# A change to a kernel

A Trainium2 kernel in raw Bass. Each change is traced through the code before it is run; then its result is given, and at the end why.

## The inputs

From the reference program:

~~~python
D_MODEL = 2048
BATCH = 1
SEQ = 256
DEPTH = 1
GRID_W = 64
CTX_LEN = 256
F32 = jnp.float32
N_BRANCH = 4
RMS_EPS = 1e-6
CONV_DIM = 512
CONV_WIDTH = 31
LN_EPS = 1e-5
SSD_HEADS = 12
SSD_HEAD_DIM = 64
SSD_DIM = SSD_HEADS * SSD_HEAD_DIM
SSD_GROUPS = 4
SSD_STATE = 128
SSD_CONV = 5
SSD_CHUNK = 128
SSD_XBC = SSD_DIM + 2 * SSD_GROUPS * SSD_STATE
SSD_IN = SSD_DIM + SSD_XBC + 2 * SSD_HEADS
FOURIER_GROUPS = 4
FOURIER_GROUP_DIM = 128
FOURIER_DIM = FOURIER_GROUPS * FOURIER_GROUP_DIM
RWKV_HEADS = 8
RWKV_HEAD_DIM = 64
RWKV_DIM = RWKV_HEADS * RWKV_HEAD_DIM
DECAY_LORA = 64
ICL_LORA = 64
GATE_LORA = 128
GN_EPS = 64e-5
RWKV_IN = 3 * RWKV_DIM + 2 * DECAY_LORA + ICL_LORA + GATE_LORA
RWKV_OFFSETS = [RWKV_DIM, 2 * RWKV_DIM, 3 * RWKV_DIM, 3 * RWKV_DIM + DECAY_LORA, 3 * RWKV_DIM + 2 * DECAY_LORA, 3 * RWKV_DIM + 2 * DECAY_LORA + ICL_LORA]
REC_IN = SSD_IN + RWKV_IN
IN_DIM = REC_IN + 2 * CONV_DIM + FOURIER_DIM + N_BRANCH * D_MODEL
D_FF = 4 * D_MODEL
def setup_inputs(seed=0):
    out = dict(first_inputs(seed))
    for name, value in second_inputs(seed + 1).items():
        if name != "x":
            out[name + "_2"] = value
    return out
def setup_inputs(seed=0):
    import zlib
    import numpy as np
    out = dict(_drawn_inputs(seed))
    spreads = {}
    factors = {'rwkv_k_k': 3.94,
     'b_ada_2': 8.0,
     'g_mix_2': 7.969,
     'b_f_2': 3.07,
     'pool_scale_2': 8.0,
     'lru_conv_b_2': 200.0,
     'lru_wa_2': 6.148,
     'lru_ba_2': 200.0,
     'lru_bi_2': 200.0,
     'lru_lambda_2': 2.819,
     'g_ffn_2': 7.356,
     'ffn_conv_b_2': 53.02}
    for name, (base, spread) in spreads.items():
        noise = np.random.default_rng([zlib.crc32(name.encode()), seed]).standard_normal(out[name].shape)
        drawn = base * np.exp(spread * noise) if base else spread * noise
        out[name] = __import__('jax').numpy.asarray(drawn.astype(out[name].dtype))
    for name, factor in factors.items():
        out[name] = (out[name] * factor).astype(out[name].dtype)
    return out
~~~

## The kernel

This version passes the check below. Parts that the changes do not touch are left out, as marked.

~~~python
from contextlib import ExitStack
import numpy as np
import concourse.bass as bass
from concourse import mybir
ALU = mybir.AluOpType
ACT = mybir.ActivationFunctionType
AX = mybir.AxisListType
F32 = mybir.dt.float32
F32R = mybir.dt.float32r
P = 128
D = 2048
T = 256
KT = D // P
# ... lines 14 to 21 left out
RW_H, RW_N, RW_DIM = 8, 64, 512
RW_C = 64
LORA, GATE_LORA = 64, 128
RW_IN = 3 * RW_DIM + 3 * LORA + GATE_LORA
# ... lines 26 to 43 left out
SLOTS = 4
G_SLOTS = 2
UNIT = KT * P
# ... lines 47 to 72 left out
SMALLS, SMALL_N = offsets([("w_aldt", KT * 88), ("w2", RW_DIM), ("a2", RW_DIM), ("g2", RW_DIM)])
SMALLS2, SMALL2_N = offsets([("wf", KT * 32), ("pool_w", 4 * P), ("lru_wa", 4 * P), ("lru_wi", 4 * P)])
def shape_constants():
# ... lines 76 to 102 left out
    both = np.stack([np.cos(w), -np.sin(w)])
# ... lines 104 to 112 left out
        self.eng, self.sem, self.n = eng, sem, 0
# ... lines 114 to 119 left out
class Banks:
    def __init__(self, full, free):
        self.full, self.free, self.used = full, free, [0] * len(full)
    def take(self, bank, n=1):
        first = self.used[bank]
        self.used[bank] += n
        return bank, first
def branch_kernel(nc, x_t, ctx_t, vecs, consts, smalls, smalls2, c_rows, mod_u, mod_r, ada_r, conv_u, ssd_u, rw_u, gate_u, bo_u, wo_u,
                  mlp_u, in2_u, out2_u, ffn_u, down2_u, out_t):
    ctx = ExitStack()
    with ctx:
        def sb(name, shape):
            return ctx.enter_context(nc.sbuf_tensor(name, shape, F32))
        def sem(name):
            return ctx.enter_context(nc.semaphore(name))
# ... lines 135 to 144 left out
        rows_buf, c_row = rows4[:, 0:G_SLOTS, :], rows4[:, G_SLOTS:, :]
# ... lines 146 to 151 left out
        WORK = (nc.sbuf_bytes_remaining // 4) // 8 * 8 - 8
        work, work_parts = sb_and_parts("work", [P, WORK])
        ps = ctx.enter_context(nc.psum_tensor("ps", [P, 8, 512], F32))
# ... lines 155 to 162 left out
        def w(at, n, **kw):
            v = work[:, at:at + n]
            assert at + n <= WORK, (at, n, WORK)
            if kw:
                names = list(kw)
                v = v.rearrange("p (" + " ".join(names) + " z) -> p " + " ".join(names) + " z", **kw)
            return v
# ... lines 170 to 175 left out
        w_ready = [sem(f"w_ready{s}") for s in range(SLOTS)]
        w_used = sem("w_used")
        bk = Banks([sem(f"bank_full{b}") for b in range(8)], [sem(f"bank_free{b}") for b in range(8)])
# ... lines 179 to 185 left out
        def emptied(use, ins):
            ins.then_inc(bk.free[use[0]], 1)
        def evacuated(eng, use):
            eng.wait_ge(bk.free[use[0]], use[1] + 1)
        def acquire(pe, use, it=None, k=0):
            if it is not None:
                pe.wait_ge(bk.free[use[0]], it * k + use[1])
            elif use[1] > 0:
                pe.wait_ge(bk.free[use[0]], use[1])
        def unit_done(eng, u, it=0, k=0):
            eng.wait_ge(w_used, u + 1 + (it * k if k else 0))
        units = [0]
        def segment(n):
            at = units[0]
            units[0] += n
            return at
        def slot(n):
            return ring[:, n % SLOTS, :]
        def fetch(sp, src, at, n, size=UNIT):
            def one(j, it, wait):
                u = at + j
                if wait:
                    sp.wait_ge(w_used, u - SLOTS + 1 + (4 * it if it is not None else 0))
                i = j if it is None else j + 4 * it
                sp.dma_start(slot(u)[:, 0:size], src[i][:, 0:size]).then_inc(w_ready[u % SLOTS], 16)
            first = 0
            if at < SLOTS:
                for j in range(SLOTS):
                    one(j, None, False)
                first = SLOTS
            if n - first >= 8:
                rounds = (n - first) // 4
                with sp.Fori(0, rounds) as it:
                    for j in range(4):
                        one(first + j, it, True)
                first += 4 * rounds
            for j in range(first, n):
                one(j, None, True)
        def unit_ready(pe, u, it=0):
            pe.wait_ge(w_ready[u % SLOTS], 16 * (u // SLOTS + 1) + 16 * it)
        def wtile(u, kt):
            return slot(u)[:, kt * P:(kt + 1) * P]
# ... lines 228 to 243 left out
        def mod_block(pe, b):
            use = block_use(b)
            acquire(pe, use)
            for q in range(4):
# ... lines 248 to 252 left out
                mm.then_inc(w_used, 1)
# ... lines 254 to 265 left out
        def fetch_rows(pool, src, first, n):
            with pool.Fori(0, n // G_SLOTS) as it:
                for j in range(G_SLOTS):
                    pool.wait_ge(row_free, it * G_SLOTS + (first + j + 1))
                    pool.dma_start(rows_buf[:, j, :], src[it * G_SLOTS + j]).then_inc(rows_ready[j], 16)
        def column(dve, dst, bias, row, tile, k, it=None, step=0):
            j = tile % G_SLOTS
            off = it * step if it is not None else 0
            dve.wait_ge(rows_ready[j], off * 16 // G_SLOTS + 16 * (tile // G_SLOTS + 1) if it is None else
# ... lines 275 to 285 left out
        class Mod:
            def sync(sp):
                fetch(sp, mod_u, seg_mod0, 32)
            def scalar(act, own):
# ... lines 290 to 294 left out
                act.activation(csT[:, :, :].rearrange("p k c -> p (k c)"), vec("c"), ACT.Sigmoid).then_inc(c_sig, 1)
            def vector(dve, own):
                dve.sem_inc(row_free, G_SLOTS)
                dve.sem_inc(col_done, G_SLOTS)
# ... lines 299 to 318 left out
        class Norm0:
            def scalar(act, own):
# ... lines 321 to 339 left out
                act.activation(rows_buf[:, :, :], c_row[:, :, :], ACT.Sigmoid).then_inc(c_row_sig, 1)
# ... lines 341 to 351 left out
            def vector(dve, own):
# ... lines 353 to 355 left out
                for b in range(BLOCKS):
# ... lines 357 to 362 left out
                    if b >= BLOCKS // 2:
                        dve.sem_inc(mods0, 1)
# ... lines 365 to 374 left out
                dve.tensor_tensor(c_row[:, :, :], c_row[:, :, :], rows_buf[:, :, :], ALU.mult).then_inc(c_row_silu, 1)
        def shift_block(act, b):
            act.wait_ge(mods0, b + 1 - BLOCKS // 2)
            act.wait_ge(h_scaled, 8 * (b - BLOCKS // 2 + 1))
            for c in range(2):
# ... lines 380 to 386 stand in the diff
                    acquire(pe, uses[o], it, k)
# ... lines 388 to 393 stand in the diff
            return hT[:, kt, :]
        def pair(b):
            return [ps[:, b, 0:T], ps[:, b, T:]]
        seg_cf = segment(12)
        cf_use = [bk.take(n % 2) for n in range(6)]
# ... lines 399 to 423 left out
        class ConvFft:
            def sync(sp):
                fetch(sp, conv_u, seg_cf, 12)
            def tensor(pe, own):
# ... lines 428 to 437 left out
                for g in range(FT):
# ... lines 439 to 442 left out
                    for i in range(2):
                        for l in range(TT):
                            at = (i * TT + l) * T
                            mm = pe.matmul(ps[:, b, g % 2 * T:(g % 2 + 1) * T], z1[:, g, l, i * P:(i + 1) * P],
# ... lines 447 to 452 stand in the diff
                acquire(pe, use)
                for t in range(CT):
                    mm = pe.matmul(ps[:, 7, 0:T], kc("ones"), src[:, t, :], start=t == 0, stop=t == CT - 1)
                mm.then_inc(bk.full[7], 1)
            def scalar(act, own):
                for n in range(6):
                    unit_done(act, seg_cf + 2 * n + 1)
                    i = n % 2 * 2
                    dst, f = ((sgT, ACT.Sigmoid), (valT, ACT.Copy), (ufT, ACT.Copy))[n // 2]
# ... lines 462 to 537 left out
        seg_ssd = segment(20)
        ssd_uses = [[bk.take(n % 2)] for n in range(3)] + [[bk.take(0), bk.take(1)] for _ in range(5)] + \
# ... lines 540 to 543 left out
        pad_zero, pad_in, conv5, silu5, a_ready, sp_abs, sp_e, sp_u, sp_ln, dt_done = (sem(n) for n in (
# ... lines 545 to 550 left out
        class SsdIn:
            def sync(sp):
                fetch(sp, ssd_u, seg_ssd, 20)
# ... lines 554 to 556 left out
            def tensor(pe, own):
# ... lines 558 to 562 left out
                mm.then_inc(bk.full[3], 1)
# ... lines 564 to 570 stand in the diff
                        for a in range(NT):
# ... lines 572 to 579 stand in the diff
                    at = a * 2 * H2
                    pe.matmul(ps[:, 4, at:at + SSD_H], kc("upto"), a_s[:, a, 0:SSD_H], start=True, stop=True)
# ... lines 582 to 587 stand in the diff
                    for g in range(SSD_G):
# ... lines 589 to 598 left out
            def scalar(act, own):
# ... lines 600 to 609 left out
                for n in range(3, 10):
                    unit_done(act, seg_ssd + 2 * n + 1)
                    for o in range(2):
                        t = 2 * (n - 3) + o
                        r = t % 2
                        if t == 0:
                            act.wait_ge(pad_zero, 1)
# ... lines 617 to 650 left out
            def vector(dve, own):
# ... lines 652 to 661 left out
                dve.sem_inc(pad_zero, 1)
# ... lines 663 to 715 left out
        use_st = [[(bk.take(3 + 2 * d), bk.take(4 + 2 * d)) for d in range(2)] for _ in range(3)]
        use_l, use_y, use_off, use_yt = {}, {}, {}, {}
        for a in range(TT):
            for q in range(3):
                for d in range(2):
                    use_l[a, q, d] = bk.take((7, 3)[d])
            use_y[a] = (bk.take(4), bk.take(5))
            for d in range(2):
                use_off[a, d] = (bk.take(6), bk.take(7))
            use_yt[a] = (bk.take(3), bk.take(4))
        use_ssdvar = bk.take(5)
        xdd_ready, st_ready, m_ready, y_ready, yz_ready, ysq, ssd_ready = (sem(n) for n in (
# ... lines 728 to 738 stand in the diff
                            acquire(pe, use)
# ... lines 740 to 743 left out
                for a in range(TT):
                    for q in range(3):
                        for d in range(2):
# ... lines 747 to 750 left out
                            for h in range(4):
                                col = d * SSD_H + 4 * q + h
# ... lines 753 to 758 stand in the diff
                        if h % 8 == 0:
                            acquire(pe, use_y[a][h // 8])
# ... lines 761 to 766 stand in the diff
                            use = use_off[a, d][h]
                            acquire(pe, use)
                            for g in range(2):
                                gg = 2 * h + g
# ... lines 771 to 776 stand in the diff
                        if n % 4 == 0:
                            acquire(pe, use)
# ... lines 779 to 784 stand in the diff
                    mm = pe.matmul(ps[:, 5, 0:T], kc("ones"), ssq[:, n, :], start=n == 0, stop=n == ST - 1)
                mm.then_inc(bk.full[5], 1)
            def scalar(act, own):
                act.wait_ge(exps_ready, 3)
                n = 0
                for a in range(TT):
                    for q in range(3):
                        for d in range(2):
# ... lines 793 to 796 left out
                            for h in range(4):
                                col = d * SSD_H + 4 * q + h
                                ins = act.activation(lq[:, d, h * P:(h + 1) * P], ps[:, use[0], h * P:(h + 1) * P], ACT.Exp,
# ... lines 800 to 809 stand in the diff
                own.settle()
                for n in use_tr:
                    evacuated(dve, n)
                for n in range(3):
# ... lines 814 to 821 left out
                    for d in range(2):
                        a = ORDER[d][n][0]
                        first = (0, 1)[d]
# ... lines 825 to 841 left out
                        dve.sem_inc(st_ready, 1)
                for a in range(TT):
# ... lines 844 to 882 left out
                    dve.sem_inc(y_ready, 1)
# ... lines 884 to 890 left out
                    dve.sem_inc(yz_ready, 1)
# ... lines 892 to 919 left out
        seg_rw = segment(14)
        rw_uses = [[bk.take(n % 2)] for n in range(2)] + [[bk.take(0), bk.take(1)] for _ in range(5)]
        rot = [0]
        def aux():
            rot[0] += 1
            return bk.take(3 + rot[0] % 5)
        use_vt = [aux() for _ in range(NT)]
        use_a = [aux() for _ in range(RT)]
# ... lines 928 to 935 stand in the diff
            if t < RT:
# ... lines 937 to 940 left out
                return vT[:, t - 2 * RT, :]
# ... lines 942 to 948 stand in the diff
                    outs = [ps[:, 0, :], ps[:, 1, :]] if both else pair(n % 2)
                    gemm_pair(pe, seg_rw + 2 * n, both_rhs if both else main_rhs, outs, rw_uses[n])
                for a in range(NT):
                    pe.wait_ge(shifted, 3 * RT)
# ... lines 953 to 956 left out
                pe.wait_ge(al_ready, 1)
# ... lines 958 to 961 left out
                pe.wait_ge(gl_ready, 1)
# ... lines 963 to 969 left out
                fill(pe, 12)
                for j in range(RT):
                    pe.wait_ge(kk_sq, j + 1)
                    acquire(pe, use_kk[j])
                    pe.matmul(ps[:, use_kk[j][0], :], kc("blk"), sq_r[:, j % 2, :], start=True, stop=True).then_inc(bk.full[use_kk[j][0]], 1)
                fill(pe, 12)
                for j in range(RT):
# ... lines 977 to 979 left out
                    pe.wait_ge(rk_ready, j + 1)
                    mm = pe.matmul(ps[:, use[0], j % 2 * T:(j % 2 + 1) * T], kc("blk"), rk_t[:, j, :], start=True, stop=True)
# ... lines 982 to 988 stand in the diff
                    pad = rpads[0:rows, t % 2]
                    if t >= 2:
                        act.wait_ge(shifted, t - 1)
                    if t < 14:
                        unit_done(act, seg_rw + 2 * n + 1)
# ... lines 994 to 999 left out
                    if ctx_too:
                        ins.then_inc(rpad_in, 1)
# ... lines 1002 to 1004 left out
                    else:
                        ins.then_inc(rpad_in, 1)
                act.wait_ge(shifted, 13)
                act.activation(lora_t, lora_t, ACT.Tanh).then_inc(lora_ready, 1)
                act.wait_ge(shifted, 14)
                act.activation(gl_r, gl_r, ACT.Sigmoid).then_inc(gl_ready, 1)
# ... lines 1011 to 1019 left out
                for j in range(RT):
                    act.wait_ge(kk_raw, j + 1)
                    if j >= 2:
                        full(act, use_kk[j - 2])
                    act.activation(sq_r[:, j % 2, :].rearrange("p (c t) -> p c t", c=2), kkT(j), ACT.Square).then_inc(kk_sq, 1)
                for j in range(RT):
                    full(act, use_kk[j])
                    if j == 1:
                        act.wait_ge(rk_ready, RT)
                    if j >= 2:
                        act.wait_ge(kk_ready, j - 1)
                    emptied(use_kk[j], act.activation((rt_r, t1_r)[j % 2], ps[:, use_kk[j][0], :], ACT.Sqrt, bias=eps(EPS_KK)))
            def vector(dve, own):
# ... lines 1033 to 1039 stand in the diff
                    rows = P if t < 14 else LORA
# ... lines 1041 to 1046 left out
                    if pads_in:
                        dve.wait_ge(rpad_in, pads_in)
# ... lines 1049 to 1054 left out
                    if t:
                        dve.wait_ge(shifted, t)
# ... lines 1057 to 1060 left out
                    dve.scalar_tensor_tensor(dst, tmp, vec("mu", t, t + 1)[0:rows], mid, ALU.mult, ALU.add).then_inc(shifted, 1)
                    first_columns(dve, 1 if n < 2 else 3 if n < 6 else 0)
                dve.wait_ge(shifted, R_TILES)
                dve.sem_inc(al_ready, 1)
                for j in range(RT):
                    own.step(dve.tensor_scalar(kkT(j), kT[:, j, :].rearrange("p (c t) -> p c t", c=2), vec("k_k", j, j + 1), None, ALU.mult))
                    own.settle()
                    dve.sem_inc(kk_raw, 1)
# ... lines 1069 to 1075 left out
                for j in range(RT):
                    dve.scalar_tensor_tensor(rk_t[:, j, :], rT[:, j, :], vec("r_k", j, j + 1), kT[:, j, 0:T], ALU.mult, ALU.mult).then_inc(rk_ready, 1)
                for j in range(RT):
# ... lines 1079 to 1082 left out
                    dve.tensor_tensor(kkT(j), kkT(j), rt.rearrange("p (c t) -> p c t", c=2), ALU.mult).then_inc(kk_ready, 1)
                    dve.wait_ge(kk_ready, j + 1)
# ... lines 1085 to 1091 left out
                dve.sem_inc(prep_ready, 1)
        CH = T // RW_C
        UN, UC = 4 * P, 4 * RW_C
        def d_mem(d):
# ... lines 1096 to 1099 left out
            free = WORK - SMALL_N + SMALLS["a2"][0]
# ... lines 1101 to 1104 left out
        assert G0 + 2304 + 2 * BIG_N <= WORK - SMALL_N + SMALLS["w2"][0]
# ... lines 1106 to 1147 stand in the diff
        rounds = []
# ... lines 1149 to 1199 left out
        def dir_cols(v, d):
# ... lines 1201 to 1213 stand in the diff
                    j, half = ROUNDS[r]
# ... lines 1215 to 1220 left out
                fill(pe, 24)
                pe.wait_ge(prep_ready, 1)
                for r, (j, half) in enumerate(ROUNDS):
# ... lines 1224 to 1226 left out
                    def products(uses, left, right):
                        for h in range(2):
                            acquire(pe, uses[h])
                        for i, (d, a) in enumerate(UNITS):
                            for odd in range(2):
                                for h in range(2):
                                    mm = pe.matmul(ps[hrows(odd), uses[h][0], blk(i)], MEM[d][0][left][hrows(h), chunk(a, odd)],
                                                   MEM[d][0][right][hrows(h), chunk(a, odd)], start=True, stop=True)
                                    if i == len(UNITS) - 1 and odd == 1:
                                        mm.then_inc(bk.full[uses[h][0]], 1)
# ... lines 1237 to 1243 left out
                    def half_squares(use, left, right, s, flip):
                        acquire(pe, use)
                        for i, (d, a) in enumerate(UNITS):
                            for odd in range(2):
                                rows = hrows(odd)
# ... lines 1249 to 1255 stand in the diff
                    products(u["m"], 0, 1)
                    for d in range(2):
# ... lines 1258 to 1260 left out
                        for a in range(TT):
# ... lines 1262 to 1268 stand in the diff
                            pe.wait_ge(rsem["q_ready"][h], 5 * r + n + 1)
                            if n == 0:
                                pe.wait_ge(rsem["t_init"][h], 2 * r + 2)
                            else:
# ... lines 1273 to 1286 stand in the diff
                        mm = pe.transpose(ps[:, use[0], blk4(i)], MEM[d][0][0][:, blk4(a)], kc("ident"))
# ... lines 1288 to 1360 left out
                    fill(pe, 3)
                    for odd in range(2):
# ... lines 1363 to 1369 stand in the diff
                            i = TT * d + c // 2
# ... lines 1371 to 1396 left out
            def scalar(act, own):
# ... lines 1398 to 1413 left out
                act.wait_ge(prep_ready, 1)
                for r, (j, half) in enumerate(ROUNDS):
                    u = rounds[r]
                    if r:
                        last = rounds[r - 1]
# ... lines 1419 to 1457 left out
            def vector(dve, own):
# ... lines 1459 to 1469 left out
                for r, (j, half) in enumerate(ROUNDS):
                    u = rounds[r]
                    if half:
                        for d in range(2):
                            own.step(dve.memset(MEM[d][2][:, 0, :], 0.0))
                            own.settle()
                            dve.sem_inc(rsem["s_zero"][d], 1)
# ... lines 1477 to 1643 left out
        seg_merge = segment(4 * PAIRS2)
# ... lines 1645 to 1665 left out
        def unit_high(u):
            if u >= MERGE_END:
                return w_high[:, u % SLOTS, :]
            if u % SLOTS == 2:
                return w_high[:, 2, :]
            if u % SLOTS == 3:
                return work_parts[:, H0:H0 + UNIT]
            i = u % SLOTS
            if u < seg_merge + SLOTS:
# ... lines 1675 to 1677 left out
        class Merge:
            def sync(sp):
                for p in range(PAIRS2):
                    for n in range(2):
# ... lines 1682 to 1690 stand in the diff
                    if p:
                        sp.wait_ge(bk.full[6], use_bo[3][1] + p)
                    else:
                        for h in range(2):
                            full(sp, rounds[-1]["y"][h])
                    sp.dma_start(bo_buf.rearrange("p k n -> p (k n)"), bo_u[p]).then_inc(bo_ready, 16)
# ... lines 1697 to 1703 stand in the diff
                fill(pe, 2 * FILLS * KT - fills_read[0])
                for p in range(PAIRS2):
                    for n in range(2):
                        use = gate_use(p, n)
                        acquire(pe, use)
                        for o in range(2):
                            u = merge_unit(p, n, o)
                            pe.wait_ge(w_split, u - SPLIT0 + 1)
                            for kt in range(KT):
                                if u == seg_merge and kt % 4 == 0:
                                    pe.wait_ge(h_split, kt // 4 + 1)
                                columns = slice(kt * P, (kt + 1) * P)
                                high, low = unit_high(u)[:, columns], ring_parts[:, u % SLOTS, columns]
# ... lines 1717 to 1720 left out
                            mm.then_inc(w_used, 1)
# ... lines 1722 to 1740 left out
            def scalar(act, own):
# ... lines 1742 to 1749 left out
                fill_gates(act, FILLS - 1, FILLS)
                for p in range(PAIRS2):
                    act.wait_ge(merged, p)
                    for n, b in enumerate(GATED):
                        for o in range(2):
                            u = merge_unit(p, n, o)
                            if u == seg_merge + 1:
# ... lines 1757 to 1759 left out
                        unit_done(act, merge_unit(p, n, 1))
                        emptied(gate_use(p, n), act.activation(gates[:, b, :], ps[:, n, :], ACT.Sigmoid))
                        if p == 0 and n == 0:
                            RwOut.scalar_out(act, own)
# ... lines 1764 to 1770 stand in the diff
                pool.dma_start(xT[:, :, :], x_t).then_inc(x_again, 16)
            def vector(dve, own):
                RwOut.vector_sums(dve, own)
                rest_unit(dve, seg_merge)
                unit_done(dve, seg_merge - 1)
# ... lines 1776 to 1778 left out
                for n in range(1, AHEAD_DVE):
                    rest_unit(dve, seg_merge + n)
                RwOut.vector_scaled(dve, own)
                m_pairs = m_all.rearrange("p (j o) t -> p j o t", o=2)
                for p in range(PAIRS2):
# ... lines 1784 to 1839 left out
        class Rms:
# ... lines 1841 to 1848 left out
            def tensor(self, pe):
                acquire(pe, self.use)
                for kt in range(KT):
                    if kt % self.step == 0:
                        pe.wait_ge(nsq, self.first + kt // self.step + 1)
                    mm = pe.matmul(ps[:, self.use[0], 0:T], kc("ones"), self.squares[:, kt, :], start=kt == 0, stop=kt == KT - 1)
                mm.then_inc(bk.full[self.use[0]], 1)
            def scalar(self, act, squared=False):
                if not squared:
                    for n in range(NPAIR):
                        self.ready(act, n)
                        both = slice(2 * n, 2 * n + 2)
                        act.activation(self.squares[:, both, :], self.src[:, both, :], ACT.Square).then_inc(nsq, 1)
# ... lines 1862 to 1892 left out
        def round_unit(act, u, off=0, size=UNIT):
            act.wait_ge(w_ready[u % SLOTS], 16 * (u // SLOTS + 1) + off * (16 // SLOTS))
            act.activation(unit_high(u)[:, 0:size], slot(u)[:, 0:size], ACT.Copy).then_inc(hi_done, 1)
# ... lines 1896 to 1904 left out
        def unit_products(pe, u, use, x, off=0, it=None, k=0, kts=KT, split=None, ready=None):
            both, top, low_half = x
# ... lines 1907 to 1922 left out
            mm.then_inc(w_used, 1)
# ... lines 1924 to 1950 left out
        class Mix:
            def sync(sp):
                fetch(sp, wo_u, seg_wo, KT)
                sp.wait_ge(merged, PAIRS2)
                sp.dma_start(smallw2, smalls2).then_inc(smalls2_in, 16)
# ... lines 1956 to 1972 left out
            def vector(dve, own):
                dve.wait_ge(merged, PAIRS2)
# ... lines 1975 to 1999 left out
        class Mlp:
            def sync(sp):
                fetch(sp, mlp_u, seg_mlp, QUARTERS * 2 * KT)
# ... lines 2003 to 2023 left out
            def vector(dve, own):
# ... lines 2025 to 2027 left out
                dve.sem_inc(act_split, 2)
                dve.sem_inc(late_free, 1)
                dve.sem_inc(late_done, 1)
# ... lines 2031 to 2066 left out
            def sync(sp):
                fetch(sp, in2_u, seg_in2, 36)
# ... lines 2069 to 2397 left out
        class Ffn2:
            def sync(sp):
                fetch(sp, out2_u, seg_out2, KT)
                first = 0
                for n, tiles in enumerate(PARTS2):
                    fetch(sp, ffn_u[2 * first:2 * (first + tiles)], seg_ffn[n], 2 * tiles)
                    fetch(sp, down2_u[KT * n:KT * (n + 1)], seg_dn[n], KT, size=tiles * P)
                    first += tiles
                for n in range(0, KT, 4):
                    sp.wait_ge(out_done, n + 4)
                    sp.dma_start(out_t[:, n:n + 4, :], y3[:, n:n + 4, :]).then_inc(x_in, 16)
                sp.wait_ge(x_in, 32 + KT // 4 * 16)
# ... lines 2410 to 2427 left out
            def scalar(act, own):
# ... lines 2429 to 2435 left out
                first = 0
                for n, tiles in enumerate(PARTS2):
# ... lines 2438 to 2455 left out
                    act.wait_ge(gmul, first + tiles)
# ... lines 2457 to 2465 left out
            def vector(dve, own):
# ... lines 2467 to 2481 left out
                dve.sem_inc(gpad_zero, 1)
# ... lines 2483 to 2485 left out
                dve.sem_inc(gact, 2)
                dve.wait_ge(nadd, 3 * KT)
                own.settle()
                first = 0
                for n, tiles in enumerate(PARTS2):
                    def multiply(at, r):
                        dve.wait_ge(gsilu, at + 1)
                        dve.wait_ge(bk.free[1], at - first + (use_ffn[n][1][1] + 1))
# ... lines 2494 to 2537 left out
                    rest_hidden(first + tiles - 1, tiles - 1, 1)
# ... lines 2539 to 2541 left out
                    first += tiles
# ... lines 2543 to 2548 left out
        with nc.Block() as block:
            @block.sync
            def _(sp):
# ... lines 2552 to 2557 stand in the diff
                Mix.sync(sp)
# ... lines 2559 to 2562 left out
            def _(pe):
# ... lines 2564 to 2566 left out
                ConvFft.tensor(pe, own)
                SsdIn.tensor(pe, own)
                SsdScan.tensor(pe, own)
# ... lines 2570 to 2634 left out
def lay_out(i):
# ... lines 2636 to 2690 left out
    first = 0
# ... lines 2692 to 2694 left out
    return dict(
# ... lines 2696 to 2700 left out
        rw_u=by_units(np.concatenate([w_in[:, rw:rw + lo + 2 * LORA], w_in[:, rw + lo + 3 * LORA:rw + RW_IN]], 1)),
        gate_u=by_units(gates), bo_u=by_units(bo, 2 * P), wo_u=by_units(i["w_o"][0]), mlp_u=mlp,
# ... lines 2703 to 2715 left out
~~~

## The check

Each version is built for the chip and then run in the instruction-level simulator with its race detector on. The run must end, and the outputs must be finite and agree with the reference within bounds. A version can fail by a data race, a semaphore race, a deadlock, NaN or inf, wrong values, a read of memory that it has not written, or a refusal by the build. The simulator fills memory that was never written with NaN and refuses most reads of bytes that still belong to an earlier tile.

## Change 1, to the kernel above

~~~diff
--- before.py
+++ after.py
@@ -380,7 +380,7 @@
                 for kt in range(block_tile(b), block_tile(b) + 4):
                     act.activation(hT[:, kt, c * T:(c + 1) * T], hT[:, kt, c * T:(c + 1) * T], ACT.Identity,
                                    bias=modT[:, kt, c:c + 1]).then_inc(h_ready, 1)
-        def gemm_pair(pe, u, rhs, outs, uses, it=None, k=0, step=0):
+        def gemm_pair(pe, u, rhs, outs, uses, it=None, k=0, step=0, between=None):
             for o in range(2):
                 unit_ready(pe, u + o, it * (step // SLOTS) if it is not None else 0)
                 if o < len(uses):
@@ -388,6 +388,8 @@
                 for kt in range(KT):
                     mm = pe.matmul(outs[o], wtile(u + o, kt), rhs(kt), start=kt == 0, stop=kt == KT - 1)
                 mm.then_inc(w_used, 1)
+                if between is not None and o == 0:
+                    between(pe)
         def main_rhs(kt):
             return hT[:, kt, 0:T]
         def both_rhs(kt):
@@ -447,6 +449,8 @@
                                            kc("dft_l", at, at + T), start=i + l == 0, stop=i + l == TT)
                     if g % 2:
                         mm.then_inc(bk.full[b], 1)
+            def tensor_mean(pe):
+                ConvFft.tensor_norm(pe, 0)
             def tensor_norm(pe, n):
                 s, src, use = ((conv_steps, cacc, use_mu), (conv_sq, csq, use_var))[n]
                 pe.wait_ge(s, 1)
@@ -564,7 +568,8 @@
                 for n in range(10):
                     both = 3 <= n < 8
                     outs = [ps[:, 0, :], ps[:, 1, :]] if both else pair(ssd_uses[n][0][0])
-                    gemm_pair(pe, seg_ssd + 2 * n, both_rhs if both else main_rhs, outs, ssd_uses[n])
+                    gemm_pair(pe, seg_ssd + 2 * n, both_rhs if both else main_rhs, outs, ssd_uses[n],
+                              between=ConvFft.tensor_mean if n == 1 else None)
                     if n == 2:
                         evacuated(pe, use_al)
                         acquire(pe, use_dt)
@@ -572,8 +577,9 @@
                             mm = pe.matmul(ps[:, 4, a * H2:(a + 1) * H2], al_dt_raw[LORA:, a * P:(a + 1) * P],
                                            kc("ident", LORA, LORA + H2)[LORA:LORA + H2], start=True, stop=True)
                         mm.then_inc(bk.full[4], 1)
-                    if n < 2:
-                        ConvFft.tensor_norm(pe, n)
+                    if n == 1:
+                        ConvFft.tensor_norm(pe, 1)
+                fill(pe, 16)
                 pe.wait_ge(a_ready, 1)
                 acquire(pe, use_cs)
                 for a in range(NT):
@@ -582,6 +588,7 @@
                     pe.matmul(ps[:, 4, at + SSD_H:at + H2], kc("from"), a_s[:, a, SSD_H:], start=True, stop=True)
                     mm = pe.matmul(ps[:, 4, at + H2:at + 2 * H2], kc("ones"), a_s[:, a, :], start=True, stop=True)
                 mm.then_inc(bk.full[4], 1)
+                fill(pe, 17)
                 pe.wait_ge(silu5, XT_TILES)
                 for a in range(TT):
                     acquire(pe, use_cb[a])
@@ -728,11 +735,60 @@
             "xdd_ready", "st_ready", "m_ready", "y_ready", "yz_ready", "ysq", "ssd_ready"))
         srt = w(E0, T)
         ssq = w(S0 + 5632, ST * T, a=ST)
+        PAIRS2 = KT // 2
+        FILLS, SSD_FILLS = 2 * PAIRS2, 3
+        FILL_PREP, FILL_ROUND, FILL_EARLY = 48, 44, 31
+        seg_ssd_fill = segment(2 * SSD_FILLS)
+        use_fill = [bk.take(k) for k in range(SSD_FILLS)]
+        fill_gate, fill_stored = sem("fill_gate"), [sem(f"fill_stored{n}") for n in range(2)]
+        gate_kept = nc.dram_tensor("gate_kept", (FILLS, P, 2 * T), F32, kind="Internal").ap()
+        fills_read = [0]
+        def stage(k):
+            if k < SSD_FILLS:
+                return w(WORK - SMALL_N + k % 2 * 2 * T, 2 * T)
+            return rows_buf[:, 0, k % 2 * 2 * T:(k % 2 + 1) * 2 * T]
+        def fill_unit(k, o):
+            return seg_ssd_fill + 2 * k + o if k < SSD_FILLS else seg_fill + 2 * (k - SSD_FILLS) + o
+        def fetch_fill(sp, k):
+            for o in range(2):
+                u = fill_unit(k, o)
+                sp.wait_ge(w_used, u - SLOTS + 1)
+                sp.dma_start(slot(u), gate_u[2 * k + o]).then_inc(w_ready[u % SLOTS], 16)
+        def fill(pe, n):
+            for i in range(fills_read[0], fills_read[0] + n):
+                k, o, kt = i // (2 * KT), i // KT % 2, i % KT
+                u = fill_unit(k, o)
+                if kt == 0:
+                    unit_ready(pe, u)
+                    if o == 0:
+                        acquire(pe, use_fill[k])
+                mm = pe.matmul(ps[:, use_fill[k][0], o * T:(o + 1) * T], wtile(u, kt), main_rhs(kt), start=kt == 0, stop=kt == KT - 1)
+                if kt == KT - 1:
+                    mm.then_inc(w_used, 1)
+            fills_read[0] += n
+        def fills_by(r):
+            return min(FILLS - 1, SSD_FILLS + (FILL_PREP + FILL_ROUND * r + FILL_EARLY) // (2 * KT)) if r >= 0 else SSD_FILLS
+        def fill_gates(act, first, last):
+            for k in range(first, last):
+                unit_done(act, fill_unit(k, 1))
+                if k >= 2:
+                    act.wait_ge(fill_stored[k % 2], 16 * (k // 2))
+                emptied(use_fill[k], act.activation(stage(k), ps[:, use_fill[k][0], :], ACT.Sigmoid))
+                evacuated(act, use_fill[k])
+                act.sem_inc(fill_gate, 1)
+        def keep_gate(sp, k):
+            sp.wait_ge(fill_gate, k + 1)
+            sp.dma_start(gate_kept[k], stage(k)).then_inc(fill_stored[k % 2], 16)
         class SsdScan:
+            def sync(sp):
+                for k in range(SSD_FILLS):
+                    fetch_fill(sp, k)
+                keep_gate(sp, 0)
             def tensor(pe, own):
                 for n in range(3):
                     for d in range(2):
                         a = ORDER[d][n][0]
+                        fill(pe, 3)
                         pe.wait_ge(xdd_ready, 2 * n + d + 1)
                         for h in range(2):
                             use = use_st[n][d][h]
@@ -753,6 +809,7 @@
                                 mm = pe.matmul(ps[:, use[0], h * P:(h + 1) * P], a_s[:, a, col:col + 1].to_broadcast([P, P]),
                                                kc(("upto", "from")[d]), start=False, stop=h == 3)
                             mm.then_inc(bk.full[use[0]], 1)
+                        fill(pe, 3)
                     for h in range(SSD_H):
                         pe.wait_ge(m_ready, a * SSD_H + h + 1)
                         b, at = 4 + h // 8, h % 8 * SSD_P
@@ -761,6 +818,7 @@
                         mm = pe.matmul(ps[:, b, at:at + SSD_P], mh[:, h, :], xs_tok[:, a, h * SSD_P:(h + 1) * SSD_P], start=True, stop=True)
                         if h in (7, SSD_H - 1):
                             mm.then_inc(bk.full[b], 1)
+                    fill(pe, 4)
                     for d in range(2):
                         pe.wait_ge(st_ready, 6)
                         for h in range(2):
@@ -771,6 +829,7 @@
                                 mm = pe.matmul(ps[:, use[0], g * 192:(g + 1) * 192], cT[:, gg, a * P:(a + 1) * P],
                                                st_s[:, d, a, gg * 192:(gg + 1) * 192], start=True, stop=True)
                             mm.then_inc(bk.full[use[0]], 1)
+                    fill(pe, 6 + a)
                     pe.wait_ge(y_ready, a + 1)
                     for n in range(ST):
                         use = use_yt[a][n // 4]
@@ -779,6 +838,7 @@
                         mm = pe.transpose(ps[:, use[0], n % 4 * P:(n % 4 + 1) * P], y_s[:, n * P:(n + 1) * P], kc("ident"))
                         if n in (3, ST - 1):
                             mm.then_inc(bk.full[use[0]], 1)
+                fill(pe, 2 * KT * SSD_FILLS - fills_read[0])
                 pe.wait_ge(ysq, 1)
                 acquire(pe, use_ssdvar)
                 for n in range(ST):
@@ -800,10 +860,12 @@
                                                      bias=ncs_s[:, a, col:col + 1])
                             emptied(use, ins)
                             n += 1
+                    fill_gates(act, a, a + 1)
                 act.wait_ge(yz_ready, 2)
                 act.activation(flat(ssq), flat(zT), ACT.Square).then_inc(ysq, 1)
                 full(act, use_ssdvar)
                 emptied(use_ssdvar, act.activation(srt, ps[:, 5, 0:T], ACT.Sqrt, bias=eps(EPS_RMS), scale=1.0 / SSD_DIM))
+                fill_gates(act, SSD_FILLS - 1, SSD_FILLS)
             def vector(dve, own):
                 dve.wait_ge(exps_ready, 4)
                 own.step(dve.tensor_tensor(wdec_s, wdec_s, dt_s, ALU.mult))
@@ -928,8 +990,8 @@
         use_g = [aux() for _ in range(2)]
         use_kk = [aux() for _ in range(RT)]
         use_bonus = [aux() for _ in range(2)]
-        rpad_zero, rpad_in, shifted, lora_ready, al_ready, gl_ready, kk_raw, kk_sq, kk_ready, rk_ready, prep_ready = (sem(n) for n in (
-            "rpad_zero", "rpad_in", "shifted", "lora_ready", "al_ready", "gl_ready", "kk_raw", "kk_sq", "kk_ready", "rk_ready",
+        rpad_in, shifted, lora_ready, al_ready, gl_ready, kk_raw, kk_sq, kk_ready, rk_ready, prep_ready = (sem(n) for n in (
+            "rpad_in", "shifted", "lora_ready", "al_ready", "gl_ready", "kk_raw", "kk_sq", "kk_ready", "rk_ready",
             "prep_ready"))
         R_TILES = 15
         def shift_dst(t):
@@ -942,7 +1004,10 @@
             return (lora_t, gl_r, al_raw)[t - 3 * RT]
         class RwIn:
             def sync(sp):
-                fetch(sp, rw_u, seg_rw, 14)
+                fetch(sp, rw_u[0:4], seg_rw, 4)
+                for k in range(1, SSD_FILLS):
+                    keep_gate(sp, k)
+                fetch(sp, rw_u[4:14], seg_rw + 4, 10)
             def tensor(pe, own):
                 for n in range(7):
                     both = n >= 2
@@ -982,7 +1047,7 @@
                     if j % 2:
                         mm.then_inc(bk.full[use[0]], 1)
             def scalar(act, own):
-                act.wait_ge(rpad_zero, 1)
+                act.wait_ge(pad_zero, 2)
                 for t in range(R_TILES):
                     n, o = t // 2, t % 2
                     rows = P if t < 14 else LORA
@@ -1033,7 +1098,7 @@
                 dve.wait_ge(ssd_ready, ST)
                 own.step(dve.memset(rpads.rearrange("p r c t -> p (r c t)"), 0.0))
                 own.settle()
-                dve.sem_inc(rpad_zero, 1)
+                dve.sem_inc(pad_zero, 1)
                 pads_in = 0
                 for t in range(R_TILES):
                     n, o = t // 2, t % 2
@@ -1106,42 +1171,8 @@
         MEM = [d_mem(d) for d in range(2)]
         BIG = [[w(G0 + 2304 + h * BIG_N + at, UN if n in (0, 4) else UC) for n, at in enumerate(BIG_AT)] for h in range(2)]
         ROUNDS = [(j, half) for j in range(RT) for half in (1, 0)]
-        PAIRS2 = KT // 2
-        FILLS = 2 * PAIRS2
-        FILL_PREP, FILL_ROUND, FILL_EARLY = 48, 56, 44
-        seg_fill = segment(2 * FILLS)
-        use_fill = [bk.take((k + 2) % 3) for k in range(FILLS)]
-        fill_gate, fill_stored = sem("fill_gate"), sem("fill_stored")
-        STAGES = 4
-        gate_kept = nc.dram_tensor("gate_kept", (FILLS, P, 2 * T), F32, kind="Internal").ap()
-        fills_read = [0]
-        def stage(k):
-            return rows_buf[:, 0, k % STAGES * 2 * T:(k % STAGES + 1) * 2 * T]
-        def fill(pe, n):
-            for i in range(fills_read[0], min(fills_read[0] + n, FILLS * 2 * KT)):
-                k, o, kt = i // (2 * KT), i // KT % 2, i % KT
-                u = seg_fill + 2 * k + o
-                if kt == 0:
-                    unit_ready(pe, u)
-                    if o == 0:
-                        acquire(pe, use_fill[k])
-                mm = pe.matmul(ps[:, use_fill[k][0], o * T:(o + 1) * T], wtile(u, kt), main_rhs(kt), start=kt == 0, stop=kt == KT - 1)
-                if kt == KT - 1:
-                    mm.then_inc(w_used, 1)
-            fills_read[0] += n
-        def fills_by(r):
-            return min(FILLS - 1, (FILL_PREP + FILL_ROUND * r + FILL_EARLY) // (2 * KT)) if r >= 0 else 0
-        def fill_gates(act, first, last):
-            for k in range(first, last):
-                unit_done(act, seg_fill + 2 * k + 1)
-                if k >= STAGES:
-                    act.wait_ge(fill_stored, 16 * (k - STAGES + 1))
-                emptied(use_fill[k], act.activation(stage(k), ps[:, use_fill[k][0], :], ACT.Sigmoid))
-                evacuated(act, use_fill[k])
-                act.sem_inc(fill_gate, 1)
-        def keep_gate(sp, k):
-            sp.wait_ge(fill_gate, k + 1)
-            sp.dma_start(gate_kept[k], stage(k)).then_inc(fill_stored, 16)
+        seg_fill = segment(2 * (FILLS - SSD_FILLS))
+        use_fill += [bk.take((k + 2) % 3) for k in range(FILLS - SSD_FILLS)]
         rsem = {n: [sem(f"{n}{d}") for d in range(2)] for n in ("dec_sum", "dec_exp", "w_exp", "abkr", "r_ready", "t_init", "q_ready", "s_zero")}
         def dec_mem(n, d):
             return c_row[:, 0, (2 * n + d) * T:(2 * n + d + 1) * T]
@@ -1201,13 +1232,10 @@
             return v[:, d * TT * RW_C:(d + 1) * TT * RW_C]
         class RwScan:
             def sync(sp):
-                for k in range(FILLS):
-                    for o in range(2):
-                        u = seg_fill + 2 * k + o
-                        sp.wait_ge(w_used, u - SLOTS + 1)
-                        sp.dma_start(slot(u), gate_u[u - seg_fill]).then_inc(w_ready[u % SLOTS], 16)
-                    if k >= 3:
-                        keep_gate(sp, k - 3)
+                for k in range(SSD_FILLS, FILLS):
+                    fetch_fill(sp, k)
+                    if k >= SSD_FILLS + 2:
+                        keep_gate(sp, k - 2)
             def tensor(pe, own):
                 pe.wait_ge(lora_ready, 1)
                 def decays(r):
@@ -1249,7 +1277,7 @@
                                 mm = pe.matmul(half_blocks(ps[rows, use[0], blk(i)], s, d != flip), left[rows, blk(i)],
                                                half_blocks(right[rows, blk(i)], s, d != flip), start=True, stop=True)
                         mm.then_inc(bk.full[use[0]], 1)
-                    fill(pe, 9)
+                    fill(pe, 7)
                     for d in range(2):
                         pe.wait_ge(rsem["abkr"][d], r + 1)
                     products(u["mt"], 1, 0)
@@ -1262,7 +1290,7 @@
                             pe.transpose(ps[:, use[0], blk4(a)], B[:, blk4(a)], kc("ident"))
                             mm = pe.transpose(ps[:, use[0], blk4(2 + a)], Kd[:, blk4(a)], kc("ident"))
                         mm.then_inc(bk.full[use[0]], 1)
-                    fill(pe, 5)
+                    fill(pe, 4)
                     for n, (x, tx, xt) in enumerate(u["lev"]):
                         for h in range(2):
                             MT, Tm, Tt, X, Q = BIG[h]
@@ -1273,14 +1301,14 @@
                                 evacuated(pe, u["lev"][n - 1][1][h])
                                 evacuated(pe, u["lev"][n - 1][2][h])
                             squares(x[h], Q, Tm)
-                        fill(pe, 3)
+                        fill(pe, 2)
                         for h in range(2):
                             MT, Tm, Tt, X, Q = BIG[h]
                             evacuated(pe, x[h])
                             if tx[h] is not None:
                                 half_squares(tx[h], Tt, X, LEVELS[n + 1], 0)
                             half_squares(xt[h], X, Tt, LEVELS[n + 1], 1)
-                        fill(pe, 3)
+                        fill(pe, 2)
                     use = u["at"]
                     acquire(pe, use)
                     for i, (d, a) in enumerate(UNITS):
@@ -1363,7 +1391,7 @@
                         evacuated(pe, u["du"][odd])
                     for n in range(len(u["s"])):
                         if 0 < n < 3:
-                            fill(pe, 3 - n)
+                            fill(pe, 2)
                         for d in range(2):
                             st = MEM[d][2]
                             c = chunks(d)[n]
@@ -1682,9 +1710,8 @@
                         for o in range(2):
                             u = merge_unit(p, n, o)
                             sp.wait_ge(w_used, u - SLOTS + 1)
-                            sp.dma_start(slot(u), gate_u[u - seg_fill]).then_inc(w_ready[u % SLOTS], 16)
+                            sp.dma_start(slot(u), gate_u[2 * FILLS + u - seg_merge]).then_inc(w_ready[u % SLOTS], 16)
                         if p == 0 and n == 0:
-                            keep_gate(sp, FILLS - 3)
                             keep_gate(sp, FILLS - 2)
                     if p == 0:
                         keep_gate(sp, FILLS - 1)
@@ -1697,7 +1724,8 @@
                     if p:
                         sp.wait_ge(merged, p)
                     else:
-                        sp.wait_ge(fill_stored, 16 * FILLS)
+                        for n in range(2):
+                            sp.wait_ge(fill_stored[n], 8 * FILLS)
                     for n, b in enumerate(KEPT):
                         sp.dma_start(gates[:, b, :], gate_kept[2 * p + n]).then_inc(kept_in, 16)
             def tensor(pe, own):
@@ -1764,7 +1792,8 @@
                             act.wait_ge(rw_ready, RT)
                             round_unit(act, seg_merge + 1 + AHEAD_ACT)
             def gpsimd(pool, own):
-                pool.wait_ge(fill_stored, 16 * FILLS)
+                for n in range(2):
+                    pool.wait_ge(fill_stored[n], 8 * FILLS)
                 pool.wait_ge(rw_ready, RT)
                 fetch_rows(pool, ada_r, ADA0, MERGE_ROWS)
                 pool.wait_ge(w_used, MERGE_END)
@@ -2552,6 +2581,7 @@
                 Mod.sync(sp)
                 ConvFft.sync(sp)
                 SsdIn.sync(sp)
+                SsdScan.sync(sp)
                 RwIn.sync(sp)
                 RwScan.sync(sp)
                 Merge.sync(sp)
~~~

### Trace

1. Hunks in order.
 - `gemm_pair` gains `between`, called after o == 0.
 - `tensor_mean` wraps `tensor_norm(pe, 0)`; it now runs inside SSD pair n = 1, and norm 1 follows that pair.
 - `SsdIn.tensor` gains fill(16) and fill(17).
 - The fill machinery moves before `SsdScan`: `seg_ssd_fill` (6 units), `use_fill` on banks 0, 1, 2, two `fill_stored` semaphores, two stages in `work` for k < 3 and two in `rows_buf` afterwards.
 - `SsdScan` gains sync, fills on PE and three gates on ACT.
 - `rpad_zero` becomes `pad_zero` at 2.
 - `RwIn.sync` splits its fetch around keep_gate(1) and keep_gate(2).
 - `seg_fill` has 26 units; fill sizes in the rounds shrink.
 - Merge changes its `gate_u` index and its waits.
 - The sync block calls `SsdScan.sync`.

2. `between`. PE order was pair 0, mean, pair 1, variance. It is now pair 0, first half of pair 1, mean, second half, variance. Bank 7 still sees `use_mu` before `use_var`. The mean moves later only past unit `seg_ssd + 2`, and the second half of pair 1 still follows it. What that unit needs, its load and bank 1 after `cf_use[5]`, waits for nothing that follows the mean. No new cycle.

3. Fill counts in the SSD phase.
 - SsdIn: 16 + 17 = 33. The last of these is i = 32: k = 1, o = 0, kt = 0.
 - State loop: 6 trips of 3 give 51.
 - Block a = 0: three q trips of 3 give 60, then 4 gives 64, then 6 gives 70.
 - Block a = 1: 79, 83, then 7 gives 90.
 - The closing `fill(pe, 2 * KT * SSD_FILLS - fills_read[0])` adds 6 and gives 96. Exactly three gates are computed.

4. Fetches. With S = `seg_ssd_fill`, unit S waits for w_used S-3 and S+1..S+3 wait for S-2..S, all met by the SSD gemms. Units S+4 and S+5 wait for S+1 and S+2, which the 33 early fills give. Only then does `keep_gate(sp, 0)` block SP, with all six units issued. The PE can therefore reach 96 without SP. RW units 0..3 wait for S+3..S+6; S+6 = `seg_rw` is reached at fill 96. The next fetch, 4..13, comes after keep_gate(2), which needs only ACT's last SSD gate. That gate waits for `fill_stored[0]` at 16, the store already issued by keep_gate(0). No cycle.

5. The split fetch. `fetch(sp, rw_u[4:14], seg_rw + 4, 10)`: 10 >= 8, so two loop rounds of 4 and then two single units. Source index j + 4*it stays in 0..9 of the slice, and the w_used waits grow by 4 per trip. For u = seg_rw+4 the wait is seg_rw+1. Correct.

6. Banks. `use_fill` takes 0, 1, 2 after all SSD takes, so fill 0 at i = 0 waits until every earlier bank-0 use is freed. The gemm use n = 8 is freed by ACT in its n loop; n = 9 frees bank 1 before i = 32. Could a transpose or `use_cb` hold an earlier take of bank 0 or 1 but come later on PE? That would hang. The takes at lines 540 to 543 are left out. The printed ones (`use_st` 3..6, `use_l` 7 and 3, `use_y`, `use_off`, `use_yt`, bank 5) stay in 3..7. RW gemms take 0 and 1 afterwards and follow fill 96 on PE. Gates 0 and 1 free those banks. This stays open on the unseen lines only.

7. ACT order. The gate for a = 0 waits for S+2 units, done in SsdIn. The gate for a = 1 waits for fill 63, which PE issues in block 0, before the block-1 `use_l` products ACT has by then consumed. Gate 2 follows the ssdvar product, itself after fill 96. Each gate waits for `free` before incrementing `fill_gate`, so SP reads a completed stage.

8. Later fill counts. Old round: 56 with early part 9 + 5 + 6L = 44, so L = 5. New early part: 7 + 4 + 20 = 31, matching `FILL_EARLY`. The change in the state loop adds 1, so the round is 56 - 13 + 1 = 44. Total: 96 + 48 + 8*44 = 496, and Merge adds 16 to 512. The removed `min` is not needed.

9. `fills_by`: r = 0..7 gives 5, 6, 8, 9, 10, 12, 13, 15. Starting fill m needs gate m-3, through both the bank and keep_gate(k-2). Before the round-2 early point, progress is below 167, so m reaches 8 and needs gate 5; fills_by(1) = 6 covers it. Before round 5: 299, m = 12, gate 9 < 10. Before round 7: 387, m = 15, gate 12 < 13. If ACT's gate point lies up to 13 fills later in the round, the next needs are still covered. No deadlock.

10. Stores. k >= 2 waits for `fill_stored[k % 2]` at 16*(k//2): k = 2 at 16 (store 0), k = 3 at 16 (store 1), k = 15 at 112. Each semaphore has one store in flight, since gate k+2 waits for store k. Totals: 8 stores each = 128 = `8 * FILLS`. SP stores 0, then 1 and 2, then 3..13, then 14 and 15: all sixteen.

11. Stage memory for k < 3. `WORK - SMALL_N` starts `w_aldt` (16*88 = 1408 columns); stages cover 0..1023, below `w2`. Its PE readers, the alpha and dt product into bank 3, are early in SsdIn, and ACT's gate waits for a later w_used, with PE completing in order. Overwriting is safe there.

12. What overwrites the stage while stores 1 and 2 read it? The assertion lets `BIG` run up to `SMALLS["w2"]`, so it may enter these columns in round 0, before the gates that wait for stores 1 and 2. The waits on `fill_stored` are only in `fill_gates` and Merge. The Trainium skill's DMA page says that completion is not FIFO per issuing engine, so whether the RW fetches behind the stores fence them depends on the DMA engines that each uses. G0 and the value of WORK are not printed, so overlap is not established. In time the stores come a whole RwIn earlier, with ten more unit loads behind them on the same queue.

13. `pad_zero`: the printed increments are one in SsdIn and one in RwIn; waits are for 1 and 2. The second cannot be met by the first alone. The index `2 * FILLS + u - seg_merge` starts at 32, as the old one did. `seg_rw` shifts by 6, but `slot` and `unit_ready` follow u. `seg_merge` is unchanged, since 6 + 14 + 26 = 14 + 32. Both `rows_buf` stages fit the old four.

14. Weighing. Counts, units and gates close with exact numbers. The riskiest new access is the `work` stage for k = 1 and 2 against `BIG`; only the old reader side is closed, by `unit_done(act, fill_unit(k, 1))`, and its reuse rests on unseen offsets. Second is a hidden take of bank 0 or 1. Neither is shown as a fault by the printed lines, so the forecast is a pass, with a data race as the main alternative.

Verdict before the run: it passes the check (chance of passing: 64 in 100).

### Result

The version passed the check. It also gave the right result on a Trainium2 chip.

## Why change 1 passed

A near version failed with a semaphore race:

~~~text
SemaphoreRace: Activation (I-12768) waits for semaphore $166 fill_stored >= 16, which can be met by SP (I-210) (incremented it to 16) and also by SP (I-220) (incremented it to 32): on hardware the wait may pass after either.
~~~

From that version to this one (the hunks that bear on the fault; 7 others are left out):

~~~diff
--- before.py
+++ after.py
@@ -741,14 +741,11 @@
         seg_ssd_fill = segment(2 * SSD_FILLS)
         use_fill = [bk.take(k) for k in range(SSD_FILLS)]
-        fill_gate, fill_stored = sem("fill_gate"), sem("fill_stored")
+        fill_gate, fill_stored = sem("fill_gate"), [sem(f"fill_stored{n}") for n in range(2)]
         gate_kept = nc.dram_tensor("gate_kept", (FILLS, P, 2 * T), F32, kind="Internal").ap()
         fills_read = [0]
-        def stages(k):
-            return 2 if k < SSD_FILLS else 4
         def stage(k):
             if k < SSD_FILLS:
                 return w(WORK - SMALL_N + k % 2 * 2 * T, 2 * T)
-            i = (k - SSD_FILLS) % 4
-            return rows_buf[:, 0, i * 2 * T:(i + 1) * 2 * T]
+            return rows_buf[:, 0, k % 2 * 2 * T:(k % 2 + 1) * 2 * T]
         def fill_unit(k, o):
             return seg_ssd_fill + 2 * k + o if k < SSD_FILLS else seg_fill + 2 * (k - SSD_FILLS) + o
@@ -775,7 +772,6 @@
             for k in range(first, last):
                 unit_done(act, fill_unit(k, 1))
-                before = k - stages(k)
-                if before >= (0 if k < SSD_FILLS else SSD_FILLS):
-                    act.wait_ge(fill_stored, 16 * (before + 1))
+                if k >= 2:
+                    act.wait_ge(fill_stored[k % 2], 16 * (k // 2))
                 emptied(use_fill[k], act.activation(stage(k), ps[:, use_fill[k][0], :], ACT.Sigmoid))
                 evacuated(act, use_fill[k])
@@ -783,5 +779,5 @@
         def keep_gate(sp, k):
             sp.wait_ge(fill_gate, k + 1)
-            sp.dma_start(gate_kept[k], stage(k)).then_inc(fill_stored, 16)
+            sp.dma_start(gate_kept[k], stage(k)).then_inc(fill_stored[k % 2], 16)
         class SsdScan:
             def sync(sp):
~~~

The easiest place to break is reuse of a stage by ACT while SP's store may still be reading it. Gates 0 and 2 share `stage(0)`. After ACT raises `fill_gate` to 2, SP may have stores 0 and 1 both in flight.

In the near version both raised one `fill_stored`, and gate 2 waited for 16. The message says that `>= 16` can be met by I-210 or by I-220, likely stores 0 and 1. The Trainium skill's DMA page gives the rule: two DMAs in flight must not share a semaphore on which a wait counts only the earlier one, because increments of the later one can fill the count and completion is not FIFO. On a chip gate 2 could then overwrite bytes that store 0 still reads; not run.

This version increments `fill_stored[k % 2]` and waits for `16 * (k // 2)` on the same one. Store 2 is issued only after gate 2 has raised `fill_gate` to 3, and gate 2 has by then passed its wait for store 0. So each semaphore has at most one store outstanding: gate 3 waits for 16 on semaphore 1, gate 15 for 112, and Merge for 128 on each. Both stage areas use `k % 2`, so the semaphore matches the buffer, also across the change to `rows_buf` at k = 3.

The trace in hindsight. The forecast was right. Step 10 decided it: one store in flight per semaphore, with the right counts. Two sentences are too broad, without effect on the verdict. Step 9 says that fill m needs gate m-3 through both the bank and SP: fill 3 takes bank 2 after fill 2 and so needs gate 2, and fill 4 is fetched after `keep_gate(2)`. The bank rule holds only from m = 6; gate 2 is raised in `SsdScan`, so nothing blocks. Step 1 says that the fill sizes in the rounds shrink, but one in the state loop grows from 1 to 2, as step 8 counts. Recounted: 33, 51, 70, 90 and 96 fills; 31 early and 44 per round; 496 plus 16 gives 512; `seg_merge` stays 46 units past the SSD segment.

Step 6 on hidden bank takes, step 11 on the reader of `w_aldt` and step 12 on `BIG` rest partly on left-out lines. The pass shows no hang from the takes and no race reported on the stages. It does not show whether `BIG` overlaps them or what orders it. The chip run gave right values, which proves no ordering there.

To carry over. When stores from rotating buffers can overlap in flight, check for every wait for a buffer's reuse that each increment of its semaphore which it does not count is ordered after that wait or after the increments that it counts.
